# A change to a kernel

A Trainium2 kernel in Tile for eight cores. Each change is traced through the code before it is run; then its result is given, and at the end why.

## The inputs

From the reference program:

~~~python
D_MODEL = 1024
BATCH = 1
SEQ = 512
DEPTH = 2
HEAD_DIM = 64
HEADS_PER_GROUP = 4
GROUP_WIDTH = HEADS_PER_GROUP * HEAD_DIM
N_MIXERS = 4
D_MIX = N_MIXERS * GROUP_WIDTH
MLA_Q_RANK = 192
MLA_KV_RANK = 128
MLA_NOPE_DIM = HEAD_DIM
MLA_ROPE_DIM = 32
MLA_V_DIM = HEAD_DIM
ROPE_THETA = 10000.0
Q_BLOCK = 128
MOBA_BLOCK = 256
MOBA_TOPK = 3
MOBA_Q_CHUNK = 32
CONV_WIDTH = 31
NUM_BUCKETS = 32
MAX_DISTANCE = 1024
NORM_EPS = 1e-6
COLS_MLA = MLA_Q_RANK + MLA_KV_RANK + MLA_ROPE_DIM
COLS_SB = 3 * GROUP_WIDTH
COLS_MOBA = 3 * GROUP_WIDTH
COLS_CONV = 2 * GROUP_WIDTH
COLS_GATE = D_MIX
D_IN_PROJ = COLS_MLA + COLS_SB + COLS_MOBA + COLS_CONV + COLS_GATE
SPLITS = [COLS_MLA, COLS_MLA + COLS_SB, COLS_MLA + COLS_SB + COLS_MOBA,
          COLS_MLA + COLS_SB + COLS_MOBA + COLS_CONV]
kernel_name = "hymba_mla_stickbreak_moba_conformer"
_drawn_inputs = setup_float32
def setup_float32(seed: int = 0) -> dict:
    key = jax.random.key(0)
    ks = jax.random.split(key, 16)
    f32 = jnp.float32
    def nrm(k, shape, fan_in):
        return jax.random.normal(k, shape, f32) * (fan_in ** -0.5)
    def gain(k, shape):
        return 1.0 + 0.05 * jax.random.normal(k, shape, f32)
    return {
        "x": jax.random.normal(ks[0], (BATCH, SEQ, D_MODEL), f32),
        "pre_norm_g": gain(ks[1], (DEPTH, D_MODEL)),
        "w_in": nrm(ks[2], (DEPTH, D_MODEL, D_IN_PROJ), D_MODEL),
        "mla_q_norm_g": gain(ks[3], (DEPTH, MLA_Q_RANK)),
        "mla_w_uq": nrm(ks[4], (DEPTH, MLA_Q_RANK, HEADS_PER_GROUP * (MLA_NOPE_DIM + MLA_ROPE_DIM)), MLA_Q_RANK),
        "mla_kv_norm_g": gain(ks[5], (DEPTH, MLA_KV_RANK)),
        "mla_w_ukv": nrm(ks[6], (DEPTH, MLA_KV_RANK, HEADS_PER_GROUP * (MLA_NOPE_DIM + MLA_V_DIM)), MLA_KV_RANK),
        "rel_bias": 0.2 * jax.random.normal(ks[7], (NUM_BUCKETS, HEADS_PER_GROUP), f32),
        "conv_dw_w": nrm(ks[8], (DEPTH, CONV_WIDTH, GROUP_WIDTH), CONV_WIDTH),
        "conv_dw_b": 0.02 * jax.random.normal(ks[9], (DEPTH, GROUP_WIDTH), f32),
        "conv_ln_g": gain(ks[10], (DEPTH, GROUP_WIDTH)),
        "conv_ln_b": 0.02 * jax.random.normal(ks[11], (DEPTH, GROUP_WIDTH), f32),
        "conv_pw_w": nrm(ks[12], (DEPTH, GROUP_WIDTH, GROUP_WIDTH), GROUP_WIDTH),
        "conv_pw_b": 0.02 * jax.random.normal(ks[13], (DEPTH, GROUP_WIDTH), f32),
        "w_out": nrm(ks[14], (DEPTH, D_MIX, D_MODEL), D_MIX),
        "post_norm_g": gain(ks[15], (DEPTH, D_MODEL)),
    }
def setup_float32(seed=0):
    import zlib
    import numpy as np
    out = dict(_drawn_inputs(seed))
    spreads = {}
    factors = {'mla_q_norm_g': 6.989,
     'mla_kv_norm_g': 3.938,
     'conv_ln_b': 3.807,
     'conv_dw_b': 2.779,
     'conv_pw_b': 3.793}
    for name, (base, spread) in spreads.items():
        noise = np.random.default_rng([zlib.crc32(name.encode()), seed]).standard_normal(out[name].shape)
        drawn = base * np.exp(spread * noise) if base else spread * noise
        out[name] = __import__('jax').numpy.asarray(drawn.astype(out[name].dtype))
    for name, factor in factors.items():
        out[name] = (out[name] * factor).astype(out[name].dtype)
    return out
def setup_inputs():
    return {k: jnp.asarray(v).astype(jnp.bfloat16) for k, v in setup_float32(0).items()}
~~~

## The kernel

This version passes the check below. Parts that the changes do not touch are left out, as marked.

~~~python
import contextlib
import math
import types
import numpy as np
import concourse.bass as bass
from concourse import mybir
BF = mybir.dt.bfloat16
F32 = mybir.dt.float32
F32R = mybir.dt.float32r
ACT = mybir.ActivationFunctionType
OP = mybir.AluOpType
AX = mybir.AxisListType
GROUPS = [list(range(8))]
EPS = 1e-6
WARM0 = 5
NEG = -30000.0
ORDERS = ((
    "hq cast CV K cem ce xg Q kT XS qT x4 SBs kmr KN zcm TAP km VM cvs UQ zc vml CT MOs csrc r12 tc G nmb "
    "qm qmr Pb bst MS gem V crs nma Db ge sp Pa cn CUM vsm sg ST MT Da aT cv2 AT csem PTbA PTbD PVS "
    "PTaD PTaA PVO cse oas2 PVM oas1 GC obs to sT gecm tm PW gec OP1 sgc yc ym OP2 OP3 "
), (
    "hq K Q kT CV qT SBs cem ce kmr KN zcm UQ VM km MOs qm xg r12 zc XS nmb G x4 Pb qmr TAP vml gem "
    "MS cvs Db sp ge CT V csrc nma tc sg Pa CUM bst vsm crs Da aT MT cn ST AT PTbD PTbA PVS cv2 PTaA "
    "PVO csem oas1 cse oas2 PTaD to sT PVM PW obs yc tm OP1 OP2 ym OP3 "
))
BUCKET_STARTS = [1, 2, 3, 4, 5, 6, 7, 8, 9, 10, 11, 12, 13, 14, 15, 16,
                 21, 27, 35, 46, 59, 77, 99, 128, 166, 216, 280, 363, 470]
def input_shard_spec():
    return {"x": (None, ("core_a", "core_b", "hbm"), None)}
def bf16_array(a):
    import ml_dtypes
    return np.asarray(a, np.float32).astype(ml_dtypes.bfloat16)
def constants():
    p = np.arange(128)
    ident = np.eye(128)
    anti = np.eye(128)[::-1]
    neg_tri = -(p[:, None] >= p[None, :]).astype(np.float32)
    neg_one = -np.ones((128, 128))
    pair = ((p[:, None] % 64) == (p[None, :] % 64)).astype(np.float32) / 1024.0
    per_half = []
    for hf in range(2):
        row = 64 * (p // 32) + p % 32 + 32 * hf
        sb = np.concatenate(
            [np.where(128 * kb + p[:, None] < row[None, :], 0.0, NEG) for kb in range(2)], 1)
# ... lines 45 to 51 left out
    cf = np.zeros((8, 128, 320), np.float32)
# ... lines 53 to 59 left out
        row = 64 * (q // 32) + q % 32 + 32 * hf
# ... lines 61 to 76 left out
def kernel(tc, ins, outs):
# ... lines 78 to 80 left out
    cf_dram = nc.inline_tensor(cf_np, "const_f32")
    ip_dram = nc.inline_tensor(ip_np, "const_ident")
    oh_dram = nc.inline_tensor(oh_np, "const_onehot")
    bvec = nc.dram_tensor("bias_vec", [4096], BF)
    spid = nc.sync.partition_id()
    sh, shf = spid // 2, spid % 2
# ... lines 87 to 91 left out
    with tc.sbuf_pool(name="sb", bufs=1) as sb, \
            tc.psum_pool(name="ps", bufs=1) as pp, contextlib.ExitStack() as stack:
        def st(name, shape, dt=BF):
            return sb.tile(shape, dt, name=name)
        def tmp(name, shape, dt=BF):
            return sb.tile(shape, dt, name=name, tag=name)
        def bank(b, dt=F32):
            return pp.tile([128, 512 if dt == F32 else 1024], dt, name=f"bank{b}", tag=f"b{b}")
        def order(inst, after, sync=True):
            cls = mybir.DependencyClass.Sync if sync else mybir.DependencyClass.NoSync
            tc.add_manual_dep(inst.ins, after.ins.name,
                              mybir.DependencyInfo(cls, mybir.DependencyReason.DATA), reason="order")
        def load(out, in_, after=None, eng=None):
            d = (eng or nc.sync).dma_start(out=out, in_=in_)
            if after is not None:
                order(d, after)
            return d
        class InOrder:
            def __init__(self, eng):
                self.eng, self.last = eng, None
            def follow(self, inst):
                if self.last is not None:
                    order(inst, self.last, sync=False)
                self.last = inst
                return inst
            def __getattr__(self, name):
                call = getattr(self.eng, name)
                return lambda *a, **k: self.follow(call(*a, **k))
        pe, pool, vec, act = (InOrder(e) for e in (nc.tensor, nc.gpsimd, nc.vector, nc.scalar))
        xb = st("xb", [128, 512])
        for half in range(2):
            load(out=xb[64 * half:64 * half + 64, :], in_=ins["x"][0][:, 512 * half:512 * half + 512])
        ip = st("ip", [128, 324])
        nc.scalar.dma_start(out=ip[:], in_=ip_dram[:, :])
        ident, pair_b = ip[:, 0:128], ip[:, 128:256]
        nc.scalar.preload_act_table_set("natural_log_exp_and_others")
        cb_src = cb_dram[bass.ds(shf, 1)].rearrange("o p n -> (o p) n")
        cb = st("cb", [128, 896])
        anti = cb[:, 0:128]
        neg_tri, neg_one = cb[:, 128:256], cb[:, 256:384]
        sb_mask = cb[:, 384:640].rearrange("p (k q) -> p k q", k=2)
        ml_mask = cb[:, 640:896]
        cf = st("cf", [128, 320], F32)
        junkw = st("junkw", [128, 512])
        pool.memset(junkw[:], 0.0)
        pair = st("pair", [128, 128], F32)
        vec.tensor_copy(pair[:], pair_b)
        def warm(n):
            w = bank(7)
            for _ in range(n):
                pe.matmul(w[:], junkw[:, 0:128], junkw[:], start=True, stop=True)
        warm(WARM0)
        gpre = st("gpre", [128, 2, 512])
        gpost = st("gpost", [128, 2, 512])
        def load_gain(t, src, l, after=None):
            for half in range(2):
                a = src[l:l + 1, 512 * half:512 * half + 512]
                load(out=t[64 * half:64 * half + 64, l], in_=bass.AP(
                    tensor=a.tensor, offset=a.offset, ap=[[0, 64], [1, 512]]), after=after)
        load_gain(gpre, ins["pre_norm_g"], 0)
        def load_gains(after):
            for half in range(2):
                a = ins["post_norm_g"][:, 512 * half:512 * half + 512]
                load(out=gpost[64 * half:64 * half + 64], in_=bass.AP(
                    tensor=a.tensor, offset=a.offset, ap=[[0, 64], [1024, 2], [1, 512]]), after=after)
            load_gain(gpre, ins["pre_norm_g"], 1, after)
        dwraw = st("dwraw", [32, 2, 32])
        oh = sb.tile([33, 1024], BF, name="oh", tag="yn")
        relb = st("relb", [33, 4])
# ... lines 161 to 167 left out
        def wi(l):
            return w_in[l].rearrange("(c p) n -> p c n", p=128)
        def load_wm(l, after=None):
            wm = wms[l]
            load(out=wm[:, :, 0:352], in_=wi(l)[:, :, 0:352], after=after)
        def swap_wm(l):
            wm = wms[l]
            pool.tensor_copy(wm[:, :, 352:368], wm[:, :, 336:352])
            pool.tensor_copy(wm[:, :, 368:384], wm[:, :, 320:336])
        def load_qkv(l, i, after=None):
            for m in range(2):
                d = load(out=wqkvs[l][:, :, i, m, :],
                         in_=wi(l)[:, :, bass.ds(352 + 768 * m + 256 * i + sh * 64, 64)], after=after)
            return d
        def load_wc(l, after=None):
            for i in range(2):
                d = load(out=wcs[l][:, :, i, :], in_=wi(l)[:, :, bass.ds(1888 + 256 * i + spid * 32, 32)],
                         after=after)
            return d
        def load_wg(l, after=None):
            for m in range(3):
                load(out=wghs[l][:, :, m], in_=wi(l)[:, :, bass.ds(2400 + 256 * m + sh * 64, 64)], after=after)
        def load_wgc(l, after=None):
            load(out=wgcs[l][:], in_=wi(l)[:, :, 3168:3424], after=after)
        def load_wo(l, after, parts=range(4)):
            for n in parts:
                if n < 2:
                    load(out=wos[l][64 * n:64 * n + 64, 0:4, :],
                         in_=w_out[l][256 * n + 256:256 * n + 512].rearrange("(h d) n -> d h n", d=64),
                         after=after)
                else:
                    c, row = ((6, 768), (4, 0))[n - 2]
                    load(out=wos[l][:, c:c + 2, :],
                         in_=w_out[l][row:row + 256].rearrange("(c p) n -> p c n", p=128), after=after)
        load_wm(0)
        load_qkv(0, 1)
        load(out=oh[:], in_=oh_dram[:, :])
        load(out=relb[0:32, :], in_=ins["rel_bias"][:, :])
        load(out=dwraw[0:31], in_=ins["conv_dw_w"][:, :, bass.ds(spid * 32, 32)].rearrange("l t c -> t l c"))
        load(out=dwraw[31:32], in_=ins["conv_dw_b"][:, bass.ds(spid * 32, 32)].rearrange("(o l) c -> o l c", o=1))
        glat = st("glat", [128, 2, 3])
        load(out=glat[:, :, 0], in_=ins["mla_q_norm_g"][:, 0:128].rearrange("o p -> p o"))
        load(out=glat[0:64, :, 1], in_=ins["mla_q_norm_g"][:, 128:192].rearrange("o p -> p o"))
        load(out=glat[:, :, 2], in_=ins["mla_kv_norm_g"][:, :].rearrange("o p -> p o"))
        load(out=cf[:], in_=cf_dram[bass.ds(spid, 1)].rearrange("o p n -> (o p) n"))
        uqa = st("uqa", [128, 2, 96])
        uqb = st("uqb", [64, 2, 96])
        uq = ins["mla_w_uq"]
        ukv = st("ukv", [128, 2, 128])
        bv = sb.tile([4, 1024], BF, name="bv", tag="ge")
        hank = st("hank", [128, 2, 512])
        lnp = st("lnp", [128, 2, 2, 2])
        lnpf = st("lnpf", [128, 2, 2, 2], F32)
        wpw = st("wpw", [128, 2, 2, 256])
        pwb = st("pwb", [128, 2, 2])
        def bias_table():
            for i in range(2):
                ps = bank(5 + 2 * i)
                pe.matmul(ps[0:4, :], relb[:], oh[:, 512 * i:512 * i + 512], start=True, stop=True)
                (vec.tensor_copy if i else act.copy)(bv[:, 512 * i:512 * i + 512], ps[0:4, :])
        def store_bias(after):
            d = load(out=bvec[:].rearrange("(h n) -> h n", h=4), in_=bv[:])
            order(d, after, sync=False)
        def load_hank():
            for pb in range(4):
                a = bvec[bass.ds(sh * 1024 + 32 + 64 * pb - 32 * shf, 1)]
                load(out=hank[32 * pb:32 * pb + 32], in_=bass.AP(
                    tensor=a.tensor, offset=a.offset, ap=[[1, 32], [256, 2], [1, 512]]))
        def load_mla(after):
            load(out=uqa[:], in_=uq[:, 0:128, bass.ds(sh * 96, 96)].rearrange("l r n -> r l n"), after=after)
            load(out=uqb[:], in_=uq[:, 128:192, bass.ds(sh * 96, 96)].rearrange("l r n -> r l n"), after=after)
            load(out=ukv[:], in_=ins["mla_w_ukv"][:, :, bass.ds(sh * 128, 128)].rearrange("l r n -> r l n"),
                 after=after)
        def load_small(after):
            small = [(lnp[:, n], src.rearrange("l (c p) -> p l c", p=128))
                     for n, src in enumerate((ins["conv_ln_g"], ins["conv_ln_b"]))]
            small.append((pwb[:], ins["conv_pw_b"].rearrange("l (c p) -> p l c", p=128)))
            small.append((wpw[:].rearrange("p l c n -> p (l c) n"),
                          ins["conv_pw_w"].rearrange("l (c p) n -> p (l c) n", p=128)))
            for out, in_ in small:
                load(out=out, in_=in_, after=after)
        ident_r = st("ident_r", [128, 128], F32R)
# ... lines 250 to 257 left out
        def cast_mla():
            for dst, src in ((wuqa, uqa), (wuqb, uqb)):
                pool.tensor_copy(dst[:, :, 0:96], src[:])
                pool.tensor_copy(dst[:, :, 96:112], src[:, :, 80:96])
                pool.tensor_copy(dst[:, :, 112:128], src[:, :, 64:80])
            pool.tensor_copy(wukv[:], ukv[:])
        dwts = [st(f"dwt{l}", [128, 9], F32) for l in range(2)]
        wdw = [st(f"wdw{l}", [128, 8, 32]) for l in range(2)]
        x4 = st("x4", [128, 544])
        pool.memset(x4[:, 0:32], 0.0)
        def taps_table():
            ps = bank(3)
            for l in range(2):
                for r in range(4):
                    pe.matmul(ps[32 * r:32 * r + 32, 9 * l:9 * l + 9], dwraw[:, l, :],
                              ip[0:32, 256 + 9 * r:265 + 9 * r], start=True, stop=True,
                              tile_position=(0, 32 * r))
            for l in range(2):
                vec.tensor_copy(dwts[l][:], ps[:, 9 * l:9 * l + 9])
            for l in range(2):
                pool.tensor_tensor(wdw[l][:], ip[:, 292:324].unsqueeze(1).to_broadcast([128, 8, 32]),
                                   dwts[l][:, 0:8].unsqueeze(2).to_broadcast([128, 8, 32]), OP.mult)
        epst = st("epst", [128, 1], F32)
        pool.memset(epst[:], EPS)
        def rsqrt(out, in_):
            act.activation(out, in_, ACT.Ln, bias=epst[0:out.shape[0], :])
            act.activation(out, out, ACT.Exp, scale=-0.5)
        def rstd_pair(name, ss):
            ps = bank(3)
            pe.matmul(ps[:, 0:1], pair[:], ss, start=True, stop=True)
            r = tmp(name, [128, 1], F32)
            rsqrt(r[:], ps[:, 0:1])
            return r
        def sum_squares(name, src):
            junk = tmp("sqjunk", [128, 512])
            ss = tmp(name, [128, 1], F32)
            act.activation(junk[:], src, ACT.Square, accum_out=ss[:])
            return ss
# ... lines 296 to 305 left out
        slots = list(cc.sems)
        def broadcast(dst, src, pattern, how):
            recv = slots.pop(0)
            with tc.high_priority():
                inc = cc.remote_dma_broadcast_einops(dst, src, remote_sem=recv, **{how: pattern})
                pool.follow(cc.last_trigger)
                cc.wait_inc(recv, inc, acquire=[dst])
                e = pool.memset(evt[0:1, len(slots):len(slots) + 1], 0.0)
            return e
        stats = [st(f"stat{q}", [128, 4], F32) for q in range(2)]
        vec.memset(stats[1][:], 0.0)
        wrow = [4 * (k % 2) + k // 2 for k in range(8)]
        def mm(*a, **k):
            k["skip_group_check"] = True
            return pe.matmul(*a, **k)
        def sig_min(e, v):
            vec.tensor_scalar(e, v, -40.0, None, OP.max)
        def sig_act(e):
            act.activation(e, e, ACT.Exp, scale=-1.0)
            act.activation(e, e, ACT.Ln, bias=1.0)
            act.activation(e, e, ACT.Exp, scale=-1.0)
        def times(out, a, b):
            vec.tensor_tensor(out, a, b, OP.mult)
        xcur = xb[:]
        for l in range(2):
            wm, wqkv, wc, wgh, wgc, wo = wms[l], wqkvs[l], wcs[l], wghs[l], wgcs[l], wos[l]
            if l == 0:
                junk = tmp("yg", [128, 512], F32)
                act.activation(junk[:], xcur, ACT.Square, accum_out=stats[0][:, 3:4])
                rstd = rstd_pair("prs", stats[0][:, 3:4])
            h = tmp("h", [128, 512], F32R)
            tps = (bank(2), bank(4))
            hgs = hgs_all[l]
            hts = []
            htl = tmp("htl", [128, 8, 64])
            halves = [slice(256 * i, 256 * i + 256) for i in range(2)]
            for cols in halves:
                vec.scalar_tensor_tensor(h[:, cols], xcur[:, cols], rstd[:], gpre[:, l, cols],
                                               OP.mult, OP.mult)
            for i, cols in enumerate(halves):
# ... lines 346 to 357 left out
            def own(k):
                return hts[k // 4][:, k % 4, :]
            def full(k):
                return hgs[k // 4], k % 4
# ... lines 362 to 368 left out
            def gate_mm(b):
                gcp = bank(b)
                for o in range(2):
                    for k in range(8):
                        mm(gcp[:, 64 * o:64 * o + 64], wgc[:, wrow[k], 128 * o:128 * o + 128], own(k),
                           start=k == 0, stop=k == 7)
                return gcp
            def gate_pre():
                sig_min(gec[:], gcp[:, 0:128])
                sig_act(gec[:])
                times(sgc[:], gcp[:, 0:128], gec[:])
# ... lines 380 to 385 left out
                    for k in range(8):
                        mm(latv[p0:p1, s, :], wm[:, wrow[k], c0:c1], htl[:, k, :] if n else own(k),
                           start=n == 0 and s == 0 and k == 0, stop=k == 7 and n == 1,
                           tile_position=(0, p0))
            lsq = tmp("lsq", [128, 3, 64])
            act.activation(lsq[:], latv, ACT.Square)
            if l == 0:
                taps_table()
                bias_table()
                store_bias(e_h)
                load_qkv(0, 0, after=e_h)
                load_wc(0, after=e_h)
                load(out=cb[:], in_=cb_src[:, :], after=e_h)
                load_hank()
                load_mla(e_h)
                load_wg(0, e_h)
                load_qkv(0, 2, after=e_h)
                load_small(e_h)
            else:
                gcp = gate_mm(5)
            lst = bank(4)
            mm(lst[:, 0:64], ones[:], lsq[:, 0, :], start=True, stop=False)
            mm(lst[:, 0:64], ones[0:64, :], lsq[0:64, 1, :], start=False, stop=True)
            mm(lst[:, 64:128], ones15[:], lsq[:, 2, :], start=True, stop=True)
            warm(2)
            lrs = tmp("lrs", [128, 2, 64], F32)
            lts = st(f"lts{l}", [128, 3, 64], F32R)
            pool.memset(lts[96:128, 1, :].bitcast(F32), 0.0)
            k1 = tmp("k1", [96, 64], F32)
            k2 = tmp("k2", [96, 64], F32)
            vec.tensor_tensor(k1[64:96, :], latv[64:96, 1, :], cf[64:96, 0:64], OP.mult)
            vec.tensor_tensor(k2[64:96, :], latv[96:128, 1, :], cf[96:128, 0:64], OP.mult)
            vec.tensor_tensor(lts[64:96, 1, :], k1[64:96, :], k2[64:96, :], OP.add)
            act.activation(lrs[:].rearrange("p s r -> p (s r)"), lst[:, 0:128], ACT.Ln,
                                 bias=epst[:], scale=1.0 / 192)
            act.activation(lrs[:], lrs[:], ACT.Exp, scale=-0.5)
            for s, n, r in ((0, 128, 0), (1, 64, 0), (2, 128, 1)):
                vec.scalar_tensor_tensor(lts[0:n, s, :], latv[0:n, s, :], glat[0:n, l, s:s + 1],
                                               lrs[0:n, r, :], OP.mult, OP.mult)
            lg = lgs[l]
            e_l = broadcast(lg[:], lts[:], "R p s a -> S p s R a", how="repeat")
            if l == 0:
                load_wgc(0, after=e_l)
                load_wo(0, e_l, (0, 1))
            else:
                gate_pre()
                load_wg(1, after=e_l)
                load_wo(1, after=e_l)
            hq = tmp("hq", [128, 8, 256])
            def moba_mask(s, t):
                n = 512 if t else 256
                mm(s[:, 0:n], anti, hank[:, 1 - t, 0:n], start=False, stop=True)
            def mla_mask(s, t):
                mm(s[:, 256 * t:256 * t + 256], ident, ml_mask, start=False, stop=True)
            class Softmax:
                def __init__(self, tag):
                    self.tag = tag
                def maxes(self):
                    self.nm = tmp(f"nm{self.tag}", [128, 2], F32)
                    for t, s in enumerate(self.s):
                        vec.tensor_reduce(self.nm[:, t:t + 1], s, AX.X, OP.max, negate=True)
                def exps(self):
                    self.rs = tmp(f"rs{self.tag}", [128, 2], F32)
                    self.P = tmp(f"P{self.tag}", [128, 768])
                    for t, (s, lo, n) in enumerate(zip(self.s, (0, 256), (256, 512))):
                        act.activation(self.P[:, lo:lo + n], s, ACT.Exp,
                                       bias=self.nm[:, t:t + 1], accum_out=self.rs[:, t:t + 1])
                def norm(self):
                    vec.reciprocal(self.rs[:], self.rs[:])
                    self.D = tmp(f"D{self.tag}", [128, 2, 128])
                    for t in range(2):
                        pool.tensor_scalar(self.D[:, t, :], ident, self.rs[:, t:t + 1], None, OP.mult)
                def transposes(self, banks):
                    P, D = self.P, self.D
                    self.pa, self.pb = bank(banks[0]), bank(banks[1])
                    for kb in range(2):
                        mm(self.pa[:, 256 * kb:256 * kb + 128], P[:, 128 * kb:128 * kb + 128], D[:, 0, :],
                           start=True, stop=True)
                        mm(self.pa[:, 256 * kb + 128:256 * kb + 256], P[:, 256 + 128 * kb:384 + 128 * kb],
                           D[:, 1, :], start=True, stop=True)
                    for kb in range(2, 4):
                        mm(self.pb[:, 128 * (kb - 2):128 * (kb - 1)], P[:, 256 + 128 * kb:384 + 128 * kb],
                           D[:, 1, :], start=True, stop=True)
                    self.PT = tmp(f"PT{self.tag}", [128, 768])
                def copy_a(self):
                    act.copy(self.PT[:, 0:512], self.pa[:])
                def copy_b(self):
                    vec.tensor_copy(self.PT[:, 512:768], self.pb[:, 0:256])
# ... lines 474 to 486 left out
            def gated(dst, o, m):
                for t in range(2):
                    times(dst[:, 4 * t:4 * t + 4].rearrange("p s a -> p (s a)"), o[64 * t:64 * t + 64, 0:128],
                          sg[64 * t:64 * t + 64, 128 * m:128 * m + 128])
# ... lines 491 to 511 left out
            chunks = [(ya[:, c, :], c) for c in range(4)] + [(yc[:, c, :], 6 + c) for c in range(2)] + \
                [(ym[:, c, :], 4 + c) for c in range(2)]
            def zreg(kb, t):
                if kb < 2:
                    return v.z[0][:, 256 * kb + 128 * t:256 * kb + 128 * t + 128]
                return v.z[1][:, 128 * (kb - 2):128 * (kb - 2) + 128]
            def spreg(kb, t):
                if kb < 2:
                    return sps[0][:, 256 * kb + 128 * t:256 * kb + 128 * t + 128]
                return sps[1][:, 128 * (kb - 2):128 * (kb - 2) + 128]
            class Step:
                def K():
                    v.kps = bank(2)
                    for k in range(8):
                        hg, kk = full(k)
                        mm(v.kps[:], wqkv[:, wrow[k], 1].rearrange("p m d -> p (m d)"), hg[:, kk],
                           start=k == 0, stop=k == 7)
                def kT():
                    act.copy(kT[:], v.kps[:])
                def Q():
                    v.qps = bank(3)
                    for k in range(8):
                        hg, kk = full(k)
                        mm(v.qps[:, 0:256], wqkv[:, wrow[k], 0].rearrange("p m d -> p (m d)"),
                           hg[:, kk, :, bass.ds(thf * 32, 32)], start=k == 0, stop=k == 7)
                def qT():
                    act.mul(qT[:], v.qps[:, 0:256], 0.125)
                def hq():
                    for i in range(2):
                        pool.tensor_copy(hq[:, 4 * i:4 * i + 4].rearrange("p c (r a) -> p c r a", r=8),
                                         hgs[i][:, :, :, bass.ds(phf * 32, 32)])
                def CV():
                    v.cp = bank(4)
                    for i in (1, 0):
                        for k in range(8):
                            hg, kk = full(k)
                            for j in range(4):
                                mm(v.cp[32 * j:32 * j + 32, 128 * i:128 * i + 128], wc[:, wrow[k], i, :],
                                   hg[:, kk, 2 * j:2 * j + 2, :], start=k == 0, stop=k == 7,
                                   tile_position=(0, 32 * j))
                def cem():
                    sig_min(ce[:], v.cp[:, 128:256])
                def ce():
                    sig_act(ce[:])
                def xg():
                    times(xg[:], v.cp[:, 0:128], ce[:])
                def SBs():
                    v.z = (bank(0), bank(1))
                    for kb in range(4):
                        ks = kT[0:64, 128 * kb:128 * kb + 128]
                        if kb < 2:
                            mm(v.z[0][:, 256 * kb:256 * kb + 256], ks, qT[0:64, :], start=kb == 0, stop=False,
                               tile_position=(0, 0))
                        else:
                            mm(zreg(kb, 1), ks, qT[0:64, 128:256], start=kb == 2, stop=False,
                               tile_position=(0, 0))
                        mm(zreg(kb, kb // 2), ident, sb_mask[:, kb % 2, :], start=False, stop=False)
                def MOs():
                    moba.s = (v.z[1][:, 256:512], bank(6)[:])
                    for t, s in enumerate(moba.s):
                        n = 256 + 256 * t
                        mm(s, qT[64:128, 128 * t:128 * t + 128], kT[64:128, 0:n], start=t == 1, stop=False,
                           tile_position=(64, 0))
                        mm(s, anti, hank[:, 1 - t, 0:n], start=False, stop=True)
                def zcm():
                    for zc, z, n in zip(zcs, v.z, zns):
                        vec.tensor_scalar(zc[:], z[:, 0:n], 30.0, None, OP.min)
                def zc():
                    for zc in zcs:
                        act.activation(zc[:], zc[:], ACT.Exp)
                        act.activation(zc[:], zc[:], ACT.Ln, bias=1.0)
                def sp():
                    for sp, zc, z, n in zip(sps, zcs, v.z, zns):
                        vec.tensor_tensor(sp[:], z[:, 0:n], zc[:], OP.max)
                nmb, Pb, Db = moba.maxes, moba.exps, moba.norm
                def UQ():
                    v.ups = getattr(v, "ups", None) or bank(3)
                    mm(v.ups[:, 0:256], wuqa[:, l, :], lg[:, 0, :, bass.ds(thf * 32, 32)], start=True, stop=False)
                    mm(v.ups[:, 0:256], wuqb[:, l, :], lg[0:64, 1, :, bass.ds(thf * 32, 32)], start=False,
                       stop=True)
                def KN():
                    v.knp = bank(2)
                    mm(v.knp[:], wukv[:, l, :], lg[:, 2], start=True, stop=True)
                def VM():
                    v.ups = getattr(v, "ups", None) or bank(3)
                    for t in range(4):
                        mm(v.ups[:, 256 + 64 * t:320 + 64 * t],
                           lg[:, 2, 2 * t:2 * t + 2, :].rearrange("p r a -> p (r a)"),
                           wukv[:, l, 64:128], start=True, stop=True)
                def kmr():
                    pool.tensor_copy(km[64:96, :].rearrange("p (r a) -> p r a", r=8), lg[64:96, 1])
                def km():
                    act.copy(km[0:64, :], v.knp[0:64, :])
                def qm():
                    act.mul(qm[0:64, :], v.ups[0:64, 0:256], 96 ** -0.5)
                def r12():
                    vec.tensor_tensor(r1[64:96, :], v.ups[64:96, 0:256], cf[64:96, 64:320], OP.mult)
                    vec.tensor_tensor(r2[64:96, :], v.ups[96:128, 0:256], cf[96:128, 64:320], OP.mult)
                def qmr():
                    vec.tensor_tensor(qm[64:96, :], r1[64:96, :], r2[64:96, :], OP.add)
                def vml():
                    vec.tensor_copy(vml[:], v.ups[:, 256:512].rearrange("p (t d) -> p t d", t=4))
                def XS():
                    v.xs = bank(4)
                    mm(v.xs[:, 0:4], junkw[:, 0:128], junkw[:, 0:4], start=True, stop=False)
                    for j in range(4):
                        for r in range(4):
                            n = min(128, 512 - 128 * j - r)
                            mm(v.xs[32 * r:32 * r + 32, 128 * j + r:128 * j + r + n],
                               ident[:, 32 * j:32 * j + 32], xg[:, 0:n], start=False, stop=j == 3,
                               tile_position=(0, 32 * r))
                def x4():
                    vec.tensor_copy(x4[:, 32:544], v.xs[:])
                def TAP():
                    v.cv = bank(4)
                    for g in range(8):
                        for j in range(4):
                            c0 = 32 + 128 * j - 4 * g
                            mm(v.cv[32 * j:32 * j + 32, 0:128], wdw[l][:, g, :], x4[:, c0:c0 + 128],
                               start=g == 0, stop=g == 7, tile_position=(0, 32 * j))
                def cvs():
                    act.activation(cvs[:], v.cv[:, 0:128], ACT.Identity, bias=dwts[l][:, 8:9])
                def CT():
                    v.ctp = bank(4, BF)
                    for i in range(2):
                        pe.transpose(v.ctp[0:64, 128 * i:128 * i + 128], cvs[:, 64 * i:64 * i + 64], ident)
                def csrc():
                    vec.tensor_copy(
                        csrc[:].rearrange("p (j i) c -> p i j c", i=2),
                        v.ctp[0:64, 0:256].rearrange("p (i j c) -> p i j c", i=2, j=4))
                def cast():
                    cast_mla()
                def tc():
                    e = broadcast(cg[:], csrc[:], "R p S a -> S p R a", how="rearrange")
                    if l == 0:
                        load_wo(0, e, (2, 3))
                        load_gains(e)
# ... lines 649 to 656 left out
                def vsm():
                    vec.tensor_copy(vsm[:].rearrange("p t m d -> p (t m d)"), v.vps[:])
                def MS():
                    mla.s = (bank(3)[:, 0:256], bank(2)[:])
                    for t, s in enumerate(mla.s):
                        mm(s, qm[:, 128 * t:128 * t + 128], km[:, 0:256 + 256 * t], start=True, stop=False)
                        mm(s[:, 256 * t:256 * t + 256], ident, ml_mask, start=False, stop=True)
# ... lines 664 to 674 left out
                def aT():
                    act.activation(aT[:, 0:512], v.z[0][:], ACT.Exp)
                    act.activation(aT[:, 512:768], v.z[1][:, 0:256], ACT.Exp)
                def MT():
                    moba.transposes((6, 5))
                PTbA, PTbD = moba.copy_a, moba.copy_b
                def AT():
                    mla.transposes((2, 3))
# ... lines 683 to 691 left out
                def gem():
                    sig_min(ge[:], v.gp[:, 0:384])
                def ge():
                    sig_act(ge[:])
                def sg():
                    times(sg[:], v.gp[:, 0:384], ge[:])
                def PVS():
                    v.osb = pv(0, lambda kb: vsm[:, kb, 0, :], aT)
                def PVO():
                    v.omo = pv(6, lambda kb: vsm[:, kb, 1, :], moba.PT)
                def PVM():
                    v.oml = pv(1, lambda kb: vml[:, kb, :], mla.PT)
                def oas1():
                    gated(oas[0:64], v.osb, 1)
                def oas2():
                    gated(oas[64:128], v.omo, 2)
                def to():
                    broadcast(oag[:], oas[:], "R p S a -> S p R a", how="rearrange")
                def obs():
                    gated(obs[:], v.oml, 0)
                def tm():
                    e = broadcast(obg[:], obs[:], "R p S a -> S p R a", how="rearrange")
                    if l == 0:
# ... lines 715 to 719 left out
                        swap_wm(1)
                def bst():
                    vec.bn_stats(bst[:], cgf)
                    vec.bn_aggr(bag[:], bst[:])
                def crs():
                    rsqrt(crs[:], bag[:, 1:2])
                def cn():
                    vec.tensor_scalar(cn[:], cgf, bag[:, 0:1], crs[:], OP.subtract, OP.mult)
                    if l == 0:
                        vec.tensor_copy(lnpf[:], lnp[:])
                def ST():
                    v.stp = bank(4, BF)
                    for c in range(2):
                        pe.transpose(v.stp[:, 64 * c:64 * c + 64], cn[:, 128 * c:128 * c + 128],
                                     ident[0:64, 0:64])
                def cv2():
                    for c in range(2):
                        vec.tensor_scalar(cv2[:, c, :], v.stp[:, 64 * c:64 * c + 64], lnpf[:, 0, l, c:c + 1],
                                          lnpf[:, 1, l, c:c + 1], OP.mult, OP.add)
                def csem():
                    sig_min(cse[:], cv2f)
                def cse():
                    sig_act(cse[:])
                def sT():
                    pool.tensor_tensor(sT[:].rearrange("p c r -> p (c r)"), cv2f, cse[:], OP.mult)
                def GC():
                    v.gcp = gate_mm(6)
                def gecm():
                    sig_min(gec[:], v.gcp[:, 0:128])
                def gec():
                    sig_act(gec[:])
                def sgc():
                    times(sgc[:], v.gcp[:, 0:128], gec[:])
                def PW():
                    v.pw = bank(4)
                    for o in range(2):
                        for c in range(2):
                            mm(v.pw[:, 64 * o:64 * o + 64], wpw[:, l, c, 128 * o:128 * o + 128], sT[:, c, :],
                               start=c == 0, stop=c == 1)
                def yc():
                    for o in range(2):
                        vec.scalar_tensor_tensor(yc[:, o, :], v.pw[:, 64 * o:64 * o + 64], pwb[:, l, o:o + 1],
                                                 sgc[:, 64 * o:64 * o + 64], OP.add, OP.mult)
                def ym():
                    obv = obg[:].rearrange("p (g o f) a -> p g o (f a)", g=2, o=2)
                    for o in range(2):
                        vec.tensor_copy(ym[64 * o:64 * o + 64], obv[:, :, o, :])
                def OP1():
                    v.yps = (bank(2), bank(5))
                    out_proj(0, 4)
                def OP2():
                    out_proj(4, 6)
                def OP3():
                    out_proj(6, 8)
                def W():
                    warm(2)
            def out_proj(lo, hi):
                for q in range(2):
                    for n in range(lo, hi):
                        y, c = chunks[n]
                        for half in range(2):
                            c0 = 512 * half + 256 * q
                            mm(v.yps[q][64 * half:64 * half + 64, 0:256], y, wo[:, c, c0:c0 + 256],
                               start=n == 0, stop=n == 7, tile_position=(0, 64 * half))
            for name in ORDERS[l].split():
                if "." in name:
                    name, part = name.split(".")
                getattr(Step, name)()
            yps = v.yps
            junks = [tmp(f"sqjunk{n}", [128, 256]) for n in range(3)]
            yg = tmp("yg", [128, 512], F32)
            for q, cols in enumerate(halves):
                vec.tensor_tensor(yg[:, cols], yps[q][:, 0:256], gpost[:, l, cols], OP.mult)
                act.activation(junks[0][:], yps[q][:, 0:256], ACT.Square, accum_out=stats[q][:, 0:1])
            if l == 0:
                for q, cols in enumerate(halves):
                    act.activation(junks[1][:], yg[:, cols], ACT.Square, accum_out=stats[q][:, 2:3])
                    vec.tensor_tensor_reduce(junks[2][:], yg[:, cols], xcur[:, cols], 2.0, 0.0,
                                                   OP.mult, OP.add, stats[q][:, 1:2])
            n = 4 if l == 0 else 1
            warm(4)
            sp_ = bank(3)
            for q in range(2):
                mm(sp_[:, 0:n], pair[:], stats[q][:, 0:n], start=q == 0, stop=q == 1)
            if l == 0:
                warm(8)
            r = tmp("yr", [128, 1], F32)
            rsqrt(r[:], sp_[:, 0:1])
            if l == 0:
                spc = tmp("spc", [128, 3], F32)
                vec.tensor_copy(spc[:], sp_[:, 1:4])
                spe = tmp("spe", [128, 1], F32)
                vec.tensor_scalar(spe[:], spc[:, 2:3], EPS, None, OP.add)
                tt = tmp("ytt", [128, 1], F32)
                vec.scalar_tensor_tensor(tt[:], spc[:, 1:2], r[:], spc[:, 0:1], OP.mult, OP.add)
                rstd = tmp("yrstd", [128, 1], F32)
                act.activation(rstd[:], tt[:], ACT.Ln, bias=spe[:], scale=r[:])
                act.activation(rstd[:], rstd[:], ACT.Exp, scale=-0.5)
            xn = st(f"xn{l}", [128, 512], F32 if l == 0 else BF)
            for cols in halves:
                vec.scalar_tensor_tensor(xn[:, cols], yg[:, cols], r[:], xcur[:, cols], OP.mult, OP.add)
            xcur = xn[:]
        for i in range(2):
            xall = xalls[i]
            broadcast(xall[:], xcur[:, 256 * i:256 * i + 256], "R p f -> S p R f", how="repeat")
            for half in range(2):
                lo = 512 * half + 256 * i
                nc.sync.dma_start(out=outs[0][0][:, lo:lo + 256].rearrange("(r p) d -> p r d", p=64),
                                  in_=xall[64 * half:64 * half + 64])
~~~

## The check

Each version is built for the chip and then run in the instruction-level simulator with its race detector on. The run must end, and the outputs must be finite and agree with the reference within bounds. A version can fail by a data race, a semaphore race, a deadlock, NaN or inf, wrong values, a read of memory that it has not written, or a refusal by the build. The simulator fills memory that was never written with NaN and refuses most reads of bytes that still belong to an earlier tile. Tile gives a tile its slot at its first write; tiles of one tag take their slots in the order in which the code first writes them, while other ready work may be reordered; a deadlock over slots is found when the kernel is built.

## Change 1, to the kernel above

~~~diff
--- before.py
+++ after.py
@@ -12,16 +12,15 @@
 AX = mybir.AxisListType
 GROUPS = [list(range(8))]
 EPS = 1e-6
-WARM0 = 5
 NEG = -30000.0
 ORDERS = ((
-    "hq cast CV K cem ce xg Q kT XS qT x4 SBs kmr KN zcm TAP km VM cvs UQ zc vml CT MOs csrc r12 tc G nmb "
-    "qm qmr Pb bst MS gem V crs nma Db ge sp Pa cn CUM vsm sg ST MT Da aT cv2 AT csem PTbA PTbD PVS "
-    "PTaD PTaA PVO cse oas2 PVM oas1 GC obs to sT gecm tm PW gec OP1 sgc yc ym OP2 OP3 "
+    "hq cast K Q kT CV qT cem SM ce kmr KN xg zcm VM km UQ XS qm r12 G zc qmr x4 vml TAP gem MS nmb cvs "
+    "ge CT V csrc nma tc Pb sp Pa bst CUM Db vsm crs Da aT MT cn AT sg PTbA ST PVS PTbD PTaA cv2 PVO "
+    "oas2 csem GC oas1 cse PTaD to gecm PVM gec sT obs PW tm OP1 sgc yc OP2 ym OP3 "
 ), (
-    "hq K Q kT CV qT SBs cem ce kmr KN zcm UQ VM km MOs qm xg r12 zc XS nmb G x4 Pb qmr TAP vml gem "
-    "MS cvs Db sp ge CT V csrc nma tc sg Pa CUM bst vsm crs Da aT MT cn ST AT PTbD PTbA PVS cv2 PTaA "
-    "PVO csem oas1 cse oas2 PTaD to sT PVM PW obs yc tm OP1 OP2 ym OP3 "
+    "hq CV Q cem ce K qT xg XS kmr kT VM x4 UQ SM r12 qm qmr KN zcm TAP km G cvs vml zc nmb MS gem "
+    "CT Pb V nma csrc Pa sp tc Db CUM ge vsm bst MT Da crs PTbD AT PTbA cn sg ST aT PVO cv2 PTaA PVS "
+    "csem oas2 cse oas1 PTaD to sT PVM obs PW OP1 yc tm OP2 ym OP3 "
 ))
 BUCKET_STARTS = [1, 2, 3, 4, 5, 6, 7, 8, 9, 10, 11, 12, 13, 14, 15, 16,
                  21, 27, 35, 46, 59, 77, 99, 128, 166, 216, 280, 363, 470]
@@ -120,9 +119,10 @@
         pe, pool, vec, act = (InOrder(e) for e in (nc.tensor, nc.gpsimd, nc.vector, nc.scalar))
         xb = st("xb", [128, 512])
         for half in range(2):
-            load(out=xb[64 * half:64 * half + 64, :], in_=ins["x"][0][:, 512 * half:512 * half + 512])
+            load(out=xb[64 * half:64 * half + 64, :], in_=ins["x"][0][:, 512 * half:512 * half + 512],
+                 eng=nc.scalar if half else nc.sync)
         ip = st("ip", [128, 324])
-        nc.scalar.dma_start(out=ip[:], in_=ip_dram[:, :])
+        nc.gpsimd.dma_start(out=ip[:], in_=ip_dram[:, :])
         ident, pair_b = ip[:, 0:128], ip[:, 128:256]
         nc.scalar.preload_act_table_set("natural_log_exp_and_others")
         cb_src = cb_dram[bass.ds(shf, 1)].rearrange("o p n -> (o p) n")
@@ -140,7 +140,7 @@
             w = bank(7)
             for _ in range(n):
                 pe.matmul(w[:], junkw[:, 0:128], junkw[:], start=True, stop=True)
-        warm(WARM0)
+        warm(5)
         gpre = st("gpre", [128, 2, 512])
         gpost = st("gpost", [128, 2, 512])
         def load_gain(t, src, l, after=None):
@@ -201,15 +201,16 @@
                          in_=w_out[l][row:row + 256].rearrange("(c p) n -> p c n", p=128), after=after)
         load_wm(0)
         load_qkv(0, 1)
-        load(out=oh[:], in_=oh_dram[:, :])
-        load(out=relb[0:32, :], in_=ins["rel_bias"][:, :])
+        glat = st("glat", [128, 2, 3])
+        q = dict(eng=nc.gpsimd)
+        load(out=glat[:, :, 0], in_=ins["mla_q_norm_g"][:, 0:128].rearrange("o p -> p o"), **q)
+        load(out=glat[0:64, :, 1], in_=ins["mla_q_norm_g"][:, 128:192].rearrange("o p -> p o"), **q)
+        load(out=glat[:, :, 2], in_=ins["mla_kv_norm_g"][:, :].rearrange("o p -> p o"), **q)
+        load(out=oh[:], in_=oh_dram[:, :], **q)
+        load(out=relb[0:32, :], in_=ins["rel_bias"][:, :], **q)
+        load(out=cf[:], in_=cf_dram[bass.ds(spid, 1)].rearrange("o p n -> (o p) n"))
         load(out=dwraw[0:31], in_=ins["conv_dw_w"][:, :, bass.ds(spid * 32, 32)].rearrange("l t c -> t l c"))
         load(out=dwraw[31:32], in_=ins["conv_dw_b"][:, bass.ds(spid * 32, 32)].rearrange("(o l) c -> o l c", o=1))
-        glat = st("glat", [128, 2, 3])
-        load(out=glat[:, :, 0], in_=ins["mla_q_norm_g"][:, 0:128].rearrange("o p -> p o"))
-        load(out=glat[0:64, :, 1], in_=ins["mla_q_norm_g"][:, 128:192].rearrange("o p -> p o"))
-        load(out=glat[:, :, 2], in_=ins["mla_kv_norm_g"][:, :].rearrange("o p -> p o"))
-        load(out=cf[:], in_=cf_dram[bass.ds(spid, 1)].rearrange("o p n -> (o p) n"))
         uqa = st("uqa", [128, 2, 96])
         uqb = st("uqb", [64, 2, 96])
         uq = ins["mla_w_uq"]
@@ -233,11 +234,11 @@
                 a = bvec[bass.ds(sh * 1024 + 32 + 64 * pb - 32 * shf, 1)]
                 load(out=hank[32 * pb:32 * pb + 32], in_=bass.AP(
                     tensor=a.tensor, offset=a.offset, ap=[[1, 32], [256, 2], [1, 512]]))
-        def load_mla(after):
-            load(out=uqa[:], in_=uq[:, 0:128, bass.ds(sh * 96, 96)].rearrange("l r n -> r l n"), after=after)
-            load(out=uqb[:], in_=uq[:, 128:192, bass.ds(sh * 96, 96)].rearrange("l r n -> r l n"), after=after)
-            load(out=ukv[:], in_=ins["mla_w_ukv"][:, :, bass.ds(sh * 128, 128)].rearrange("l r n -> r l n"),
-                 after=after)
+        def load_mla():
+            load(out=uqa[:], in_=uq[:, 0:128, bass.ds(sh * 96, 96)].rearrange("l r n -> r l n"))
+            load(out=uqb[:], in_=uq[:, 128:192, bass.ds(sh * 96, 96)].rearrange("l r n -> r l n"))
+            load(out=ukv[:], in_=ins["mla_w_ukv"][:, :, bass.ds(sh * 128, 128)].rearrange("l r n -> r l n"))
+        load_mla()
         def load_small(after):
             small = [(lnp[:, n], src.rearrange("l (c p) -> p l c", p=128))
                      for n, src in enumerate((ins["conv_ln_g"], ins["conv_ln_b"]))]
@@ -333,6 +334,7 @@
                 junk = tmp("yg", [128, 512], F32)
                 act.activation(junk[:], xcur, ACT.Square, accum_out=stats[0][:, 3:4])
                 rstd = rstd_pair("prs", stats[0][:, 3:4])
+                warm(3)
             h = tmp("h", [128, 512], F32R)
             tps = (bank(2), bank(4))
             hgs = hgs_all[l]
@@ -392,22 +394,17 @@
             if l == 0:
                 taps_table()
                 bias_table()
+                load_qkv(0, 0, after=e_h)
                 store_bias(e_h)
-                load_qkv(0, 0, after=e_h)
                 load_wc(0, after=e_h)
                 load(out=cb[:], in_=cb_src[:, :], after=e_h)
                 load_hank()
-                load_mla(e_h)
-                load_wg(0, e_h)
-                load_qkv(0, 2, after=e_h)
-                load_small(e_h)
             else:
                 gcp = gate_mm(5)
             lst = bank(4)
             mm(lst[:, 0:64], ones[:], lsq[:, 0, :], start=True, stop=False)
             mm(lst[:, 0:64], ones[0:64, :], lsq[0:64, 1, :], start=False, stop=True)
             mm(lst[:, 64:128], ones15[:], lsq[:, 2, :], start=True, stop=True)
-            warm(2)
             lrs = tmp("lrs", [128, 2, 64], F32)
             lts = st(f"lts{l}", [128, 3, 64], F32R)
             pool.memset(lts[96:128, 1, :].bitcast(F32), 0.0)
@@ -425,6 +422,9 @@
             lg = lgs[l]
             e_l = broadcast(lg[:], lts[:], "R p s a -> S p s R a", how="repeat")
             if l == 0:
+                load_wg(0, e_l)
+                load_qkv(0, 2, after=e_l)
+                load_small(e_l)
                 load_wgc(0, after=e_l)
                 load_wo(0, e_l, (0, 1))
             else:
@@ -453,8 +453,8 @@
                 def norm(self):
                     vec.reciprocal(self.rs[:], self.rs[:])
                     self.D = tmp(f"D{self.tag}", [128, 2, 128])
-                    for t in range(2):
-                        pool.tensor_scalar(self.D[:, t, :], ident, self.rs[:, t:t + 1], None, OP.mult)
+                    vec.tensor_tensor(self.D[:], ident.unsqueeze(1).to_broadcast([128, 2, 128]),
+                                      self.rs[:].unsqueeze(2).to_broadcast([128, 2, 128]), OP.mult)
                 def transposes(self, banks):
                     P, D = self.P, self.D
                     self.pa, self.pb = bank(banks[0]), bank(banks[1])
@@ -555,24 +555,23 @@
                     sig_act(ce[:])
                 def xg():
                     times(xg[:], v.cp[:, 0:128], ce[:])
-                def SBs():
+                def SM():
                     v.z = (bank(0), bank(1))
+                    moba.s = (v.z[1][:, 256:512], bank(6)[:])
+                    def sb(kb):
+                        ks = kT[0:64, 128 * kb:128 * kb + 128]
+                        out, t0 = (v.z[0][:, 256 * kb:256 * kb + 256], 0) if kb < 2 else (zreg(kb, 1), 128)
+                        mm(out, ks, qT[0:64, t0:256], start=kb in (0, 2), stop=False, tile_position=(0, 0))
+                    def mo(t):
+                        mm(moba.s[t], qT[64:128, 128 * t:128 * t + 128], kT[64:128, 0:256 + 256 * t],
+                           start=t == 1, stop=False, tile_position=(64, 0))
+                    for fn, n in ((sb, 0), (mo, 1), (sb, 1), (sb, 2), (mo, 0), (sb, 3)):
+                        fn(n)
                     for kb in range(4):
-                        ks = kT[0:64, 128 * kb:128 * kb + 128]
-                        if kb < 2:
-                            mm(v.z[0][:, 256 * kb:256 * kb + 256], ks, qT[0:64, :], start=kb == 0, stop=False,
-                               tile_position=(0, 0))
-                        else:
-                            mm(zreg(kb, 1), ks, qT[0:64, 128:256], start=kb == 2, stop=False,
-                               tile_position=(0, 0))
                         mm(zreg(kb, kb // 2), ident, sb_mask[:, kb % 2, :], start=False, stop=False)
-                def MOs():
-                    moba.s = (v.z[1][:, 256:512], bank(6)[:])
-                    for t, s in enumerate(moba.s):
+                    for t in (1, 0):
                         n = 256 + 256 * t
-                        mm(s, qT[64:128, 128 * t:128 * t + 128], kT[64:128, 0:n], start=t == 1, stop=False,
-                           tile_position=(64, 0))
-                        mm(s, anti, hank[:, 1 - t, 0:n], start=False, stop=True)
+                        mm(moba.s[t], anti, hank[:, 1 - t, 0:n], start=False, stop=True)
                 def zcm():
                     for zc, z, n in zip(zcs, v.z, zns):
                         vec.tensor_scalar(zc[:], z[:, 0:n], 30.0, None, OP.min)
@@ -788,26 +787,34 @@
             yps = v.yps
             junks = [tmp(f"sqjunk{n}", [128, 256]) for n in range(3)]
             yg = tmp("yg", [128, 512], F32)
-            for q, cols in enumerate(halves):
-                vec.tensor_tensor(yg[:, cols], yps[q][:, 0:256], gpost[:, l, cols], OP.mult)
-                act.activation(junks[0][:], yps[q][:, 0:256], ACT.Square, accum_out=stats[q][:, 0:1])
+            def squares(src, q, c):
+                act.activation(junks[c // 2][:], src, ACT.Square, accum_out=stats[q][:, c:c + 1])
+            def scaled(q):
+                vec.tensor_tensor(yg[:, halves[q]], yps[q][:, 0:256], gpost[:, l, halves[q]], OP.mult)
+                if l == 0:
+                    vec.tensor_tensor_reduce(junks[2][:], yg[:, halves[q]], xcur[:, halves[q]], 2.0, 0.0,
+                                             OP.mult, OP.add, stats[q][:, 1:2])
+            def pooled(c0, c1):
+                ps = bank(3)
+                for q in range(2):
+                    mm(ps[:, 0:c1 - c0], pair[:], stats[q][:, c0:c1], start=q == 0, stop=q == 1)
+                return ps
+            scaled(0)
+            squares(yps[1][:, 0:256], 1, 0)
+            scaled(1)
+            squares(yps[0][:, 0:256], 0, 0)
+            warm(3)
+            sp_ = pooled(0, 1)
+            r = tmp("yr", [128, 1], F32)
             if l == 0:
-                for q, cols in enumerate(halves):
-                    act.activation(junks[1][:], yg[:, cols], ACT.Square, accum_out=stats[q][:, 2:3])
-                    vec.tensor_tensor_reduce(junks[2][:], yg[:, cols], xcur[:, cols], 2.0, 0.0,
-                                                   OP.mult, OP.add, stats[q][:, 1:2])
-            n = 4 if l == 0 else 1
-            warm(4)
-            sp_ = bank(3)
-            for q in range(2):
-                mm(sp_[:, 0:n], pair[:], stats[q][:, 0:n], start=q == 0, stop=q == 1)
-            if l == 0:
-                warm(8)
-            r = tmp("yr", [128, 1], F32)
-            rsqrt(r[:], sp_[:, 0:1])
-            if l == 0:
+                for q in range(2):
+                    squares(yg[:, halves[q]], q, 2)
+                rsqrt(r[:], sp_[:, 0:1])
+                warm(1)
+                sp_ = pooled(1, 4)
+                warm(6)
                 spc = tmp("spc", [128, 3], F32)
-                vec.tensor_copy(spc[:], sp_[:, 1:4])
+                vec.tensor_copy(spc[:], sp_[:, 0:3])
                 spe = tmp("spe", [128, 1], F32)
                 vec.tensor_scalar(spe[:], spc[:, 2:3], EPS, None, OP.add)
                 tt = tmp("ytt", [128, 1], F32)
@@ -815,6 +822,8 @@
                 rstd = tmp("yrstd", [128, 1], F32)
                 act.activation(rstd[:], tt[:], ACT.Ln, bias=spe[:], scale=r[:])
                 act.activation(rstd[:], rstd[:], ACT.Exp, scale=-0.5)
+            else:
+                rsqrt(r[:], sp_[:, 0:1])
             xn = st(f"xn{l}", [128, 512], F32 if l == 0 else BF)
             for cols in halves:
                 vec.scalar_tensor_tensor(xn[:, cols], yg[:, cols], r[:], xcur[:, cols], OP.mult, OP.add)
~~~

### Trace

1. Hunks in order.
 - `ORDERS`: both lists rewritten; `SBs` and `MOs` become `SM`; `WARM0` becomes a literal 5.
 - `xb` half 1 moves to the scalar queue, `ip` to gpsimd; `glat`, `oh`, `relb` to gpsimd; `cf` moves earlier on sync.
 - `load_mla()` now runs at start with no `after`.
 - `warm(3)` added in layer 0 (bank 7); `warm(2)` after `lst` removed.
 - `load_qkv(0, 0)` goes before `store_bias`; `load_wg`, `load_qkv(0, 2)`, `load_small` wait for `e_l`.
 - `norm`: two pool `tensor_scalar` become one vector `tensor_tensor` on `D`.
 - `SM`: banks 0, 1, 6, matmuls interleaved.
 - Tail: `squares`, `scaled`, `pooled`; bank 3 taken twice in layer 0.

2. Early loads. Is any operand unwritten or on a wrong queue? Loads with `spid` or `sh` offsets (`cf`, `dwraw`, `uqa`, `uqb`, `ukv`) stay on sync, whose register holds `partition_id()`; those moved to gpsimd have static addresses. `glat`, `oh`, `relb` and `ip` are bf16 tiles, and the inputs are bf16, so nothing there shows a cast. `load_mla()` is called after `uqa`, `uqb`, `uq` and `ukv` are bound. `q = dict(...)` binds a name that `pooled` and the comprehension do not read from outside. Tile orders `cast_mla` behind the loads through the tiles. Closed.

3. Delayed loads. `e_l` is assigned by `broadcast(lg[:], ...)` before `load_wg(0, e_l)`. `wgh` feeds the gates, `wqkv[..., 2]` feeds V, `lnp` is read in `cn`, `wpw` in `PW`; all are Steps run later. `store_bias` is still written before `load_hank`, and both go through `bvec`. The swap with `load_qkv(0, 0)` moves neither relative to the other.

4. Does each order keep producers before consumers? Layer 0: K, kT, KN, km on bank 2; Q, qT, VM, UQ on bank 3; CV, cem, xg, XS, x4, TAP, cvs, CT, csrc, ST, cv2, PW, yc on bank 4. MS takes banks 3 and 2 after `qm`, `r12`, `vml`, `km`. AT takes 2 and 3 after `Pa`. MT takes 6 after `Pb`. PVO takes 6 after `PTbA`, GC takes 6 after `oas2`. PVS takes 0 after `aT`, PVM takes 1 after `aT`. OP1 takes 2 and 5 after `PTaA` and `PTbD`. Layer 1 gives the same chains: `qT` before VM, `kT` before KN, `PTbA` and `PTbD` before PVO, `aT` before PVS. `tc`, `to`, `tm` keep their order, so `slots.pop(0)` hands out the same semaphores.

5. `sg` now follows `MT`, which takes bank 5. Does `v.gp` hold bank 5? The body of `G` is left out, as is `V`. `vsm` stays before MT in both orders, so the printed lines do not establish a conflict. Left open, not counted.

6. `VM` before `UQ` in the same bank 3: each VM matmul is a complete group with `start=True`; UQ's pair, `start=True` then `start=False`, has no VM matmul between. Clearing bits leaves VM's data. Closed.

7. `norm`. Operands: `ident` [128,128] bf16 as [128,2,128], `rs` [128,2] fp32 broadcast likewise, `D` bf16. All are in SBUF from partition 0, one quadrant, on the vector engine. `rs` is written by `vec.reciprocal` just before, and Tile adds the wait. Values equal the old diagonal for t = 0 and 1.

8. Tail, layer 0. `scaled(0)` reads bank 2 on vector, `squares(yps[1])` reads bank 5 on scalar; then they swap, with Tile serialising each bank. No cycle: each second access waits for a first one. `pooled(0, 1)` puts column 0 in `sp_[:, 0:1]`; `rsqrt` reads it before the second bank 3 tile is written. `pooled(1, 4)` gives columns 1, 2, 3 in `sp_[:, 0:3]`: the dot product, the yg square, the x square. `spc[:, 0:1]`, `[:, 1:2]`, `[:, 2:3]` are read in those roles. `stats[1]` column 3 is the memset zero. Layer 1 uses one column. Closed.

9. `SM`, accumulation bits. Calls run `(sb, 0), (mo, 1), (sb, 1), (sb, 2), (mo, 0), (sb, 3)`.
 - sb(0): bank 0, columns 0:256, start.
 - mo(1): bank 6, columns 0:512, start.
 - sb(1): bank 0, columns 256:512, no start, bits clear, overwrites.
 - sb(2): bank 1, columns 0:128, start; clears bank 1.
 - mo(0): bank 1, columns 256:512, no start, overwrites.
 - sb(3): bank 1, columns 128:256, no start, overwrites.
 The masks then add, and `anti` adds for t = 1 and 0. Taken in sequence, the sums are right.

10. `SM`, concurrency. Are neighbours on different row tiles kept off one bank? sb reads `kT[0:64]` at `tile_position=(0, 0)`; mo reads `kT[64:128]` at `(64, 0)`: two disjoint row groups of 64. sb(0), mo(1), sb(1) hit banks 0, 6, 0, so those neighbours differ. sb(2), mo(0), sb(3) hit banks 1, 1, 1 on row tiles 0, 64, 0, with 128 output partitions each, hence all four quadrants. The Trainium skill (TensorE: Matmul & The Clock Gate) says matmuls on different row tiles run concurrently, starting about 4 ns apart. The Trainium skill (PSUM — Partial Sum Buffer) says two TensorE writes from different row tiles of one tiling mode into one bank × quadrant raise the collision error, and that software must synchronise them; disjoint columns are no help.

11. Does anything order sb(2) against mo(0)? `pe.follow` adds `order(inst, self.last, sync=False)`, which is queue order only. Both regions belong to the one tile `bank(1)`; Tile leaves same-engine TensorE pairs to queue order, which does not cover row tiles. Before the change, each sb was followed by a full 128-row `ident` matmul, and mo(0) came after the mask of kb = 3, then full-height `anti`. That matmul occupied both row groups between the two tiles. The new order moves every mask behind sb(3), so the separators inside bank 1 are gone, in both layers.

12. Weighing. Loads, `norm`, tail and visible bank chains close. `sg` after MT rests on an omitted line. The printed fault is sb(2), mo(0), sb(3) writing bank 1 from two row tiles with nothing but issue order between. Whether the detector counts this pair is the remaining doubt. The expected first failure is a PSUM bank conflict in `SM` of layer 0.

Verdict before the run: it fails with a data race (chance of passing: 38 in 100).

### Result

The version failed with a data race.

~~~text
concourse.bass_interp.WorkerRaceCondition: Worker process crashed during simulation: 1 (exit code 1), 2 (exit code 1), 4 (exit code 1), 6 (exit code 1), 8 (exit code 1)
Worker 1 raised bass_rust.PsumBankConflict: PSUM bank conflict (core 0): PE WRITE(bank1_501) and the earlier PE WRITE(bank1_501) both use PSUM bank 7, partitions 0-31, and nothing orders them: the earlier instruction is PE instruction #347 and engine PE is only synchronized with PE instructions through #211. PSUM collision: two Tensor Engine matmuls from different row tiles (stationary operands at SBUF partitions 0 and 64, tiling mode 64x128) write the same PSUM bank quadrant (partitions 0-127 and 0-127) without ordering. The PE array runs different row tiles of one tiling mode concurrently; o [cut]
Prior Instruction I-506 :  PE Matmult out=[dt.float32@bank1_501_set:[[512, 128], [1, 128]]] in=[dt.bfloat16@qT_377_set+128:[[256, 64], [1, 128]], dt.bfloat16@kT_376_set+256:[[512, 64], [1, 128]]] start_tensor_calc=True stop_tensor_calc=False tile_size=(64, 128) tile_position=(0, 0) ldweights=False  layer=timed_kernel
Current Instruction I-507 :  PE Matmult out=[dt.float32@bank1_501_set+256:[[512, 128], [1, 256]]] in=[dt.bfloat16@kT_376_set+32768:[[512, 64], [1, 256]], dt.bfloat16@qT_377_set+16384:[[256, 64], [1, 128]]] start_tensor_calc=False stop_tensor_calc=False tile_size=(64, 128) tile_position=(64, 0) ldweights=False  layer=timed_kernel
Prior Instruction Traceback:
File "kernel.py", line 786, in kernel
getattr(Step, name)()
File "kernel.py", line 569, in SM
fn(n)
File "kernel.py", line 564, in sb
mm(out, ks, qT[0:64, t0:256], start=kb in (0, 2), stop=False, tile_position=(0, 0))
File "kernel.py", line 321, in mm
retur
~~~

## Trying a fix

Steps 10 and 11 found it. I-506 is `sb(2)`, row tile (0, 0), and I-507 is `mo(0)`, row tile (64, 0), both into `bank1_501` (PSUM bank 7), with PE synchronised only through #211. `sb(3)` repeats the slip. A repair must part the row tiles inside that bank with full-height matmuls.

~~~diff
--- before.py
+++ after.py
@@ -562,15 +562,15 @@
                         ks = kT[0:64, 128 * kb:128 * kb + 128]
                         out, t0 = (v.z[0][:, 256 * kb:256 * kb + 256], 0) if kb < 2 else (zreg(kb, 1), 128)
-                        mm(out, ks, qT[0:64, t0:256], start=kb in (0, 2), stop=False, tile_position=(0, 0))
+                        mm(out, ks, qT[0:64, t0:256], start=kb == 0, stop=False, tile_position=(0, 0))
                     def mo(t):
                         mm(moba.s[t], qT[64:128, 128 * t:128 * t + 128], kT[64:128, 0:256 + 256 * t],
-                           start=t == 1, stop=False, tile_position=(64, 0))
-                    for fn, n in ((sb, 0), (mo, 1), (sb, 1), (sb, 2), (mo, 0), (sb, 3)):
+                           start=True, stop=False, tile_position=(64, 0))
+                    def mask(kb):
+                        mm(zreg(kb, kb // 2), ident, sb_mask[:, kb % 2, :], start=False, stop=False)
+                    def bias(t):
+                        mm(moba.s[t], anti, hank[:, 1 - t, 0:256 + 256 * t], start=False, stop=True)
+                    for fn, n in ((sb, 0), (mo, 1), (sb, 1), (mo, 0), (mask, 0), (mask, 1),
+                                  (bias, 1), (bias, 0), (sb, 2), (sb, 3), (mask, 2), (mask, 3)):
                         fn(n)
-                    for kb in range(4):
-                        mm(zreg(kb, kb // 2), ident, sb_mask[:, kb % 2, :], start=False, stop=False)
-                    for t in (1, 0):
-                        n = 256 + 256 * t
-                        mm(moba.s[t], anti, hank[:, 1 - t, 0:n], start=False, stop=True)
                 def zcm():
                     for zc, z, n in zip(zcs, v.z, zns):
~~~

The interleaved run now pairs row tile 0 on bank 0 with row tile 64 on banks 6 and 1. Full-height masks and `anti` matmuls, one of them in bank 1, precede `sb(2)`. `mo(0)` now clears bank 1, so `sb(2)` and `sb(3)` overwrite clear bits in disjoint columns. Remaining risks are that the detector does not take a full-height matmul as a separator, and that the first race hid a fault in a left-out step. The earlier kernel relied on such separation, which favours passing. Chance of passing: 82 in 100.

The patched version failed with a data race.

~~~text
concourse.bass_interp.WorkerRaceCondition: Worker process crashed during simulation: 1 (exit code 1), 2 (exit code 1), 3 (exit code 1), 4 (exit code 1), 5 (exit code 1), 6 (exit code 1), 7 (exit code 1), 8 (exit code 1)
Worker 1 raised bass_rust.PsumBankConflict: PSUM bank conflict (core 0): PE WRITE(bank1_501) and the earlier PE WRITE(bank1_501) both use PSUM bank 7, partitions 0-31, and nothing orders them: the earlier instruction is PE instruction #347 and engine PE is only synchronized with PE instructions through #211. PSUM collision: two Tensor Engine matmuls from different row tiles (stationary operands at SBUF partitions 64 and 0, tiling mode 64x128) write the same PSUM bank quadrant (partitions 0-127 and 0-127) without ordering. The PE array runs different row tiles of one tiling mode concurrently; o [cut]
[cut]
~~~

### A second try, on top of the first

The first try fell short: it named the conflict rightly but chose the wrong separator. #347, the fourth call, is now `mo(0)` at row tile 64; the later write at partition 0 is likely `sb(2)`, since the instructions are cut. The full-height masks and `anti` matmuls between did not order them: PE is still synchronised only through #211. Before change 1 the wait came through the vector engine. `zcm` reads bank 1 after `sb(2)`, `sb(3)` and their masks, and `MOs` ran after `zcm` in both orders, so its write to that bank waited for the read. Merging both steps into `SM` lost that wait. A repair must put `mo(0)` and its `anti` behind `zcm`; `mo(1)` uses bank 6 and stays interleaved.

~~~diff
--- before.py
+++ after.py
@@ -15,9 +15,9 @@
 NEG = -30000.0
 ORDERS = ((
-    "hq cast K Q kT CV qT cem SM ce kmr KN xg zcm VM km UQ XS qm r12 G zc qmr x4 vml TAP gem MS nmb cvs "
+    "hq cast K Q kT CV qT cem SM ce kmr KN xg zcm MO VM km UQ XS qm r12 G zc qmr x4 vml TAP gem MS nmb cvs "
     "ge CT V csrc nma tc Pb sp Pa bst CUM Db vsm crs Da aT MT cn AT sg PTbA ST PVS PTbD PTaA cv2 PVO "
     "oas2 csem GC oas1 cse PTaD to gecm PVM gec sT obs PW tm OP1 sgc yc OP2 ym OP3 "
 ), (
-    "hq CV Q cem ce K qT xg XS kmr kT VM x4 UQ SM r12 qm qmr KN zcm TAP km G cvs vml zc nmb MS gem "
+    "hq CV Q cem ce K qT xg XS kmr kT VM x4 UQ SM r12 qm qmr KN zcm MO TAP km G cvs vml zc nmb MS gem "
     "CT Pb V nma csrc Pa sp tc Db CUM ge vsm bst MT Da crs PTbD AT PTbA cn sg ST aT PVO cv2 PTaA PVS "
     "csem oas2 cse oas1 PTaD to sT PVM obs PW OP1 yc tm OP2 ym OP3 "
@@ -562,5 +562,5 @@
                         ks = kT[0:64, 128 * kb:128 * kb + 128]
                         out, t0 = (v.z[0][:, 256 * kb:256 * kb + 256], 0) if kb < 2 else (zreg(kb, 1), 128)
-                        mm(out, ks, qT[0:64, t0:256], start=kb == 0, stop=False, tile_position=(0, 0))
+                        mm(out, ks, qT[0:64, t0:256], start=kb in (0, 2), stop=False, tile_position=(0, 0))
                     def mo(t):
                         mm(moba.s[t], qT[64:128, 128 * t:128 * t + 128], kT[64:128, 0:256 + 256 * t],
@@ -570,7 +570,11 @@
                     def bias(t):
                         mm(moba.s[t], anti, hank[:, 1 - t, 0:256 + 256 * t], start=False, stop=True)
-                    for fn, n in ((sb, 0), (mo, 1), (sb, 1), (mo, 0), (mask, 0), (mask, 1),
-                                  (bias, 1), (bias, 0), (sb, 2), (sb, 3), (mask, 2), (mask, 3)):
+                    for fn, n in ((sb, 0), (mo, 1), (sb, 1), (sb, 2), (sb, 3), (mask, 0), (mask, 1),
+                                  (mask, 2), (mask, 3), (bias, 1)):
                         fn(n)
+                def MO():
+                    mm(moba.s[0], qT[64:128, 0:128], kT[64:128, 0:256], start=False, stop=False,
+                       tile_position=(64, 0))
+                    mm(moba.s[0], anti, hank[:, 1, 0:256], start=False, stop=True)
                 def zcm():
                     for zc, z, n in zip(zcs, v.z, zns):
~~~

`zcm` waits for the last stick-breaking write to bank 1, and `MO` writes that bank after the read, so Tile's wait orders both row tiles, as in the passing kernel. `sb(2)` again clears the bank; `mo(0)` overwrites clear bits in its own columns. `zcm` depends on nothing after `MO`, so no cycle arises. The remaining risk is a fault that the race hid, such as a reordered step whose body is left out, or the new tail. Chance of passing: 84 in 100.

The patched version passed the check.

The run confirms that the wait behind `zcm` satisfies the check, though the patched version was not run on a chip. It cures the fault and keeps `mo(1)` interleaved, but gives up the overlap of `mo(0)` with `sb(2)` and `sb(3)`.

"A repair must part the row tiles inside that bank with full-height matmuls" and "The earlier kernel relied on such separation" are false. "Must put" is too strong as well: another wait would do. The other hunks passed only together.

## Why change 1 failed

Queue order is no synchronisation here, and Tile adds nothing beyond it directly between two TensorE accesses to the bank of one tile.

A full-height matmul between them did not satisfy the check either. The first try had the masks for kb = 0 and 1 and both `anti` matmuls between `mo(0)` and `sb(2)`, one of them in bank 1, and the race stayed.

What protected the lines before the change was a wait through another engine. Tile serialises two engines on one bank, so `zcm` waited for the `sb` writes, and `MOs`, later in both orders, waited for `zcm`.

A chip would be harmed: the PSUM page measures error 1004 for such pairs at 4 or more columns. The failing version was not run on a chip.

The trace in hindsight. The forecast was right about the failure. Step 10 decided it, with the part of step 11 that finds queue order alone between the row tiles. The other part of step 11 does not hold: it takes the full-height matmuls for the separators, and the first try kept such matmuls between the row tiles and still raced. The wait that change 1 removed ran through `zcm`, which the trace did not follow.

The result settles the doubt in step 12: the detector counts the pair. Step 5 rested on the left-out `G` and `V`. The patched version keeps `sg` after `MT` and passes, so no conflict shows there. The layer-0 placement in step 12 is likely; the message does not print the layer.

To carry over. When row-tiled matmuls are interleaved, list the bank and row tile of each one, not only of neighbours: issue order is not enough between different row tiles of one tiling mode in one bank × quadrant, even at disjoint columns. Check also which read by another engine used to stand between them and supply a wait. A full-height matmul on the same queue did not replace that wait in this check. Writing the row tiles to different banks, as `sb(1)` and `mo(1)` do, needs no such wait.
